# A change to a kernel

A Trainium2 kernel in Tile. Each change is traced through the code before it is run; then its result is given, and at the end why.

## The inputs

From the reference program:

~~~python
D_MODEL = 2048
BATCH = 1
SEQ = 512
DEPTH = 1
CONV_WIDTH = 3
CONV_GROUPS = 8
D_CONV = D_MODEL // 2
HGRN_HEADS = 8
HGRN_DK = 128
HGRN_DV = (D_MODEL // 2) // HGRN_HEADS
D_HGRN_K = HGRN_HEADS * HGRN_DK
D_HGRN_V = HGRN_HEADS * HGRN_DV
CHUNK = 64
D_FF = ((8 * D_MODEL // 3 + 255) // 256) * 256
N_MOD = 6
EPS = 1e-6
SPLITS = (D_CONV, D_CONV, D_CONV, D_HGRN_K, D_HGRN_K, D_HGRN_V, D_HGRN_V, D_MODEL, D_MODEL)
D_IN = sum(SPLITS)
kernel_name = "hybrid_conv_hgrn2_gated_merge_block"
_drawn_inputs = setup_inputs
def setup_inputs(seed: int = 0) -> dict:
    key = jax.random.key(seed)
    ks = jax.random.split(key, 20)
    def nrm(k, shape, fan_in):
        return jax.random.normal(k, shape, jnp.float32) * (fan_in ** -0.5)
    def gain(k, shape):
        return 1.0 + 0.02 * jax.random.normal(k, shape, jnp.float32)
    return {
        "x": jax.random.normal(ks[0], (BATCH, SEQ, D_MODEL), jnp.float32),
        "c": jax.random.normal(ks[1], (BATCH, D_MODEL), jnp.float32),
        "w_ada": nrm(ks[2], (DEPTH, D_MODEL, N_MOD * D_MODEL), D_MODEL) * 0.5,
        "b_ada": 0.02 * jax.random.normal(ks[3], (DEPTH, N_MOD * D_MODEL), jnp.float32),
        "norm_mix_g": gain(ks[4], (DEPTH, D_MODEL)),
        "w_in": nrm(ks[5], (DEPTH, D_MODEL, D_IN), D_MODEL),
        "conv_w": nrm(ks[6], (DEPTH, CONV_WIDTH, D_CONV), CONV_WIDTH),
        "lb_param": jax.random.normal(ks[7], (DEPTH + 1, D_HGRN_K), jnp.float32),
        "gnorm_g": gain(ks[8], (DEPTH, HGRN_DV)),
        "w_conv_out": nrm(ks[9], (DEPTH, D_CONV, D_MODEL), D_CONV),
        "w_hgrn_out": nrm(ks[10], (DEPTH, D_HGRN_V, D_MODEL), D_HGRN_V),
        "w_o": nrm(ks[11], (DEPTH, D_MODEL, D_MODEL), D_MODEL),
        "norm_ffn_g": gain(ks[12], (DEPTH, D_MODEL)),
        "w_ffn_gate": nrm(ks[13], (DEPTH, D_MODEL, D_FF), D_MODEL),
        "w_ffn_up": nrm(ks[14], (DEPTH, D_MODEL, D_FF), D_MODEL),
        "w_ffn_down": nrm(ks[15], (DEPTH, D_FF, D_MODEL), D_FF),
        "norm_final_g": gain(ks[16], (D_MODEL,)),
    }
def setup_inputs(seed=0):
    import zlib
    import numpy as np
    out = dict(_drawn_inputs(seed))
    spreads = {}
    factors = {'norm_mix_g': 7.437,
     'lb_param': 21.726,
     'gnorm_g': 200.0,
     'norm_ffn_g': 64.0,
     'norm_final_g': 24.111}
    for name, (base, spread) in spreads.items():
        noise = np.random.default_rng([zlib.crc32(name.encode()), seed]).standard_normal(out[name].shape)
        drawn = base * np.exp(spread * noise) if base else spread * noise
        out[name] = __import__('jax').numpy.asarray(drawn.astype(out[name].dtype))
    for name, factor in factors.items():
        out[name] = (out[name] * factor).astype(out[name].dtype)
    return out
~~~

## The kernel

This version passes the check below.

~~~python
from contextlib import ExitStack
import concourse.bass as bass
import concourse.tile as tile
from concourse import mybir
from concourse._compat import with_exitstack
F32 = mybir.dt.float32
F32R = mybir.dt.float32r
U32 = mybir.dt.uint32
AF = mybir.ActivationFunctionType
ALU = mybir.AluOpType
P = 128
T = 512
D = 2048
KC = 16
EPS = 1e-6
LEVELS = (32, 16, 8, 4, 2, 1)
NLV = len(LEVELS) + 1
LOOK = 2
COL_C = 0
COL_B = 16
COL_GM = 112
COL_GF = 128
COL_GL = 144
COL_GN = 160
COL_LB = 161
COL_CW = 177
NCOL = 201
GUARD_T = 2.0 ** -32
GUARD_A = 2.0 ** 64 - 2.0 ** 40
GUARD_C = -64.0 * 0.6931471805599453 / GUARD_A
@with_exitstack
def hybrid_block_kernel(ctx: ExitStack, tc: tile.TileContext, xt, cols, wam, war, win, wco, who, wo, wg, wu, wd,
                        cf, out):
    nc = tc.nc
    cp = ctx.enter_context(tc.tile_pool(name="const", bufs=1))
    ap_ = ctx.enter_context(tc.tile_pool(name="act", bufs=37))
    wp = ctx.enter_context(tc.tile_pool(name="wts", bufs=3))
    mm_ps = ctx.enter_context(tc.tile_pool(name="mmps", bufs=3, space=bass.MemoryType.PSUM))
    ax_ps = ctx.enter_context(tc.tile_pool(name="axps", bufs=2, space=bass.MemoryType.PSUM))
    cnt = [0]
    def nm(s):
        cnt[0] += 1
        return f"{s}{cnt[0]}"
    def act(dt=F32, shape=(P, 2, T)):
        return ap_.tile(list(shape), dt, tag="act", name=nm("a"))
    def aux(shape=(P, T)):
        return ax_ps.tile(list(shape), F32, tag="aux", name=nm("x"))
    def mmt(shape=(P, 2, T)):
        return mm_ps.tile(list(shape), F32, tag="mm", name=nm("m"))
    V, S, G, TE = nc.vector, nc.scalar, nc.gpsimd, nc.tensor
    cfs = cp.tile([P, 768 + 64 * NLV], F32, name="cfs")
    col = cp.tile([P, NCOL], F32, name="col")
    nc.sync.dma_start(col, cols)
    nc.sync.dma_start(cfs, cf)
    ident = cfs[:, 0:128]
    ones = cfs[:, 128:256]
    rmask = cfs[:, 256:768]
    cms = cfs[:, 768:768 + 64 * NLV].bitcast(U32).rearrange("p (l j) -> p l j", j=64)
    csil = cp.tile([P, KC], F32, name="csil")
    modc = cp.tile([P, 96], F32, name="modc")
    lbc = cp.tile([P, 64], F32, name="lbc")
    smat = cp.tile([P, 2, 4, P], F32, name="smat")
    rowt = cp.tile([P, T], F32, name="rowt")
    epsc = cp.tile([P, 1], F32, name="epsc")
    G.memset(epsc, EPS)
    G.memset(smat, 0.0)
    def flat(t):
        return t.rearrange("p a b -> p (a b)")
    wlist = []
    wstate = {"dma": 0, "prep": 0, "use": 0, "raw": {}, "hl": {}}
    def w_dma():
        i = wstate["dma"]
        if i >= len(wlist):
            return
        raw = wp.tile([P, 1024], F32, tag="raw", name=nm("wr"))
        nc.sync.dma_start(raw, wlist[i])
        wstate["raw"][i] = raw
        wstate["dma"] = i + 1
    def w_prep():
        i = wstate["prep"]
        if i >= len(wlist):
            return
        while wstate["dma"] <= i:
            w_dma()
        raw = wstate["raw"].pop(i)
        hi = wp.tile([P, 4, 256], F32R, tag="hi", name=nm("wh"))
        lo = wp.tile([P, 4, 256], F32R, tag="lo", name=nm("wl"))
        S.copy(flat(hi), raw)
        V.tensor_tensor(flat(lo), raw, flat(hi).bitcast(F32), op=ALU.subtract)
        wstate["hl"][i] = (hi, lo)
        wstate["prep"] = i + 1
    def next_w(look=LOOK):
        i = wstate["use"]
        while wstate["prep"] <= min(i + look, len(wlist) - 1):
            w_prep()
        while wstate["dma"] <= min(i + look + 1, len(wlist) - 1):
            w_dma()
        wstate["use"] = i + 1
        return wstate["hl"].pop(i)
    background = []
    def bg(n=1):
        for _ in range(n):
            while background:
                try:
                    next(background[0])
                    break
                except StopIteration:
                    background.pop(0)
    def drain():
        while background:
            bg()
    def split(src, eng=None):
        hi, lo = act(F32R), act(F32R)
        S.copy(flat(hi), flat(src))
        V.tensor_tensor(flat(lo), flat(src), flat(hi).bitcast(F32), op=ALU.subtract)
        return hi, lo
    def kslice(pairs, kc):
        hi, lo = pairs[kc // 2]
        return hi[:, kc % 2, :], lo[:, kc % 2, :]
    def mm3(ps, w, kc, n, a, first, last):
        hi, lo = w
        ah, al = a
        wh = hi[:, kc, n * P:(n + 1) * P]
        wl = lo[:, kc, n * P:(n + 1) * P]
        TE.matmul(ps, wh, ah, start=first, stop=False)
        TE.matmul(ps, wh, al, start=False, stop=False)
        TE.matmul(ps, wl, ah, start=False, stop=last)
    def proj(pairs, nkq, k0=0, nbg=1):
        ps = mmt()
        for kq in range(nkq):
            w = next_w()
            for kc in range(4):
                a = kslice(pairs, k0 + kq * 4 + kc)
                for n in range(2):
                    mm3(ps[:, n, :], w, kc, n, a, kq == 0 and kc == 0, kq == nkq - 1 and kc == 3)
            bg(nbg)
        return ps
    def rstd(ps, n):
        t = act()
        V_in = t[:, 0, :]
        S.activation(V_in, ps, AF.Sqrt, bias=epsc, scale=1.0 / n)
        V.reciprocal(t[:, 1, :], V_in)
        return t[:, 1, :]
    def bc2(a):
        return a.unsqueeze(1).to_broadcast([P, 2, T])
    def winblk(j):
        return [win[j, kq] for kq in range(4)]
    for kq in range(4):
        for j in (12, 16, 24):
            wlist.append(win[j, kq])
    for hp in range(4):
        if hp:
            wlist.extend(winblk(12 + hp) + winblk(16 + hp) + winblk(24 + hp))
        wlist.extend(winblk(20 + hp))
    for j in range(8):
        wlist.extend(winblk(36 + j))
    for j in range(8):
        wlist.extend([who[j, kq] for kq in range(2)])
    for j in range(4):
        wlist.extend(winblk(4 + j) + winblk(8 + j) + winblk(j))
    for j in range(8):
        wlist.extend(winblk(28 + j) + [wco[j, kq] for kq in range(2)])
    for j in range(8):
        wlist.extend([wo[j, kq] for kq in range(4)])
    FG = (3, 3, 2, 2, 1)
    g0 = 0
    for g in FG:
        for hpair in range(2 * g0, 2 * (g0 + g)):
            wlist.extend([wg[hpair, kq] for kq in range(4)])
            wlist.extend([wu[hpair, kq] for kq in range(4)])
        for j in range(8):
            wlist.extend([wd[j, kq] for kq in range(g0, g0 + g)])
        g0 += g
    S.activation(csil, col[:, COL_C:COL_C + KC], AF.Silu)
    c32 = act()
    c32v = flat(c32)[:, 0:KC * 32].rearrange("p (k m) -> p k m", m=32)
    V.tensor_copy(c32v, csil.unsqueeze(2).to_broadcast([P, KC, 32]))
    xn = []
    ms = aux()
    for j in range(8):
        xp = act()
        nc.sync.dma_start(xp, xt[j])
        sq = act()
        S.activation(flat(sq), flat(xp), AF.Square)
        for n in range(2):
            TE.matmul(ms, ones, sq[:, n, :], start=(j == 0 and n == 0), stop=(j == 7 and n == 1))
        xn.append(xp)
    rs = rstd(ms, D)
    for j in range(8):
        V.tensor_tensor(xn[j], xn[j], bc2(rs), op=ALU.mult)
    h = []
    pq, pf, pg = mmt(), mmt(), mmt()
    wq = None
    for n in range(KC):
        aps = aux()
        for kq in range(4):
            wt = act()
            nc.sync.dma_start(flat(wt), wam[n, kq])
            wv = flat(wt).rearrange("p (k n) -> p k n", k=4)
            for k in range(4):
                TE.matmul(aps[32 * k:32 * k + 32, 0:256], c32v[:, kq * 4 + k, :], wv[:, k, :],
                          start=(kq == 0), stop=(kq == 3), skip_group_check=True)
        arow = act()
        ar = flat(arow)[:, 0:256]
        S.copy(ar, aps[:, 0:256])
        tps = aux()
        for i in range(2):
            TE.transpose(tps[:, i * P:(i + 1) * P], ar[:, i * P:(i + 1) * P], ident)
        scol = cp.tile([P, 6], F32, name=nm("scol"), tag="scol", bufs=3)
        V.tensor_reduce(scol[:, 0:2], tps[:, 0:256].rearrange("p (i q r) -> p i q r", q=4, r=32)[:, :, :, 0],
                        axis=mybir.AxisListType.X, op=ALU.add)
        V.tensor_scalar(scol[:, 2:3], scol[:, 0:1], col[:, COL_B + 16 + n:COL_B + 17 + n], 1.0, op0=ALU.add, op1=ALU.add)
        V.tensor_tensor(scol[:, 3:4], scol[:, 2:3], col[:, COL_GM + n:COL_GM + n + 1], op=ALU.mult)
        V.tensor_tensor(scol[:, 4:5], scol[:, 1:2], col[:, COL_B + n:COL_B + n + 1], op=ALU.add)
        j, e = n // 2, n % 2
        if e == 0:
            hh, hl = act(F32R), act(F32R)
            h.append((hh, hl))
        V.tensor_scalar(xn[j][:, e, :], xn[j][:, e, :], scol[:, 3:4], scol[:, 4:5], op0=ALU.mult, op1=ALU.add)
        S.copy(hh[:, e, :], xn[j][:, e, :])
        V.tensor_tensor(hl[:, e, :], xn[j][:, e, :], hh[:, e, :].bitcast(F32), op=ALU.subtract)
        if n % 4 == 0:
            wq = [next_w(0) for _ in range(3)]
        for w, ps in zip(wq, (pq, pf, pg)):
            for m in range(2):
                mm3(ps[:, m, :], w, n % 4, m, kslice(h, n), n == 0, n == KC - 1)
    lt = lbc[:, 0:8]
    V.tensor_tensor(lt, col[:, COL_LB:COL_LB + 8], col[:, COL_LB + 8:COL_LB + 16], op=ALU.max)
    V.tensor_tensor(lbc[:, 8:16], col[:, COL_LB:COL_LB + 8], lt, op=ALU.subtract)
    V.tensor_tensor(lbc[:, 16:24], col[:, COL_LB + 8:COL_LB + 16], lt, op=ALU.subtract)
    S.activation(lbc[:, 8:24], lbc[:, 8:24], AF.Exp)
    V.tensor_tensor(lbc[:, 24:32], lbc[:, 8:16], lbc[:, 16:24], op=ALU.add)
    V.reciprocal(lbc[:, 32:40], lbc[:, 24:32])
    lbv = lbc[:, 40:48]
    olb = lbc[:, 48:56]
    V.tensor_tensor(lbv, lbc[:, 8:16], lbc[:, 32:40], op=ALU.mult)
    V.tensor_scalar(olb, lbv, -1.0, 1.0, op0=ALU.mult, op1=ALU.add)
    def vproj():
        ps = mmt((P, 4, 256))
        for kq in range(4):
            hi, lo = next_w()
            for kc in range(4):
                ah, al = kslice(h, kq * 4 + kc)
                f, l = kq == 0 and kc == 0, kq == 3 and kc == 3
                for t in range(4):
                    ts_ = slice(t * P, (t + 1) * P)
                    TE.matmul(ps[:, t, :], ah[:, ts_], hi[:, kc, :], start=f and t % 2 == 0, stop=False, skip_group_check=True)
                    TE.matmul(ps[:, t, :], al[:, ts_], hi[:, kc, :], start=False, stop=False, skip_group_check=True)
                    TE.matmul(ps[:, t, :], ah[:, ts_], lo[:, kc, :], start=False, stop=l, skip_group_check=True)
            bg()
        return ps
    def evac_qfg(hp, pq, pf, pg):
        E = act()
        S.activation(flat(E), flat(pf), AF.Exp, scale=-1.0)
        q = act()
        S.activation(flat(q), flat(pq), AF.Silu)
        sg = act()
        S.activation(flat(sg), flat(pg), AF.Silu)
        return q, E, sg
    def evac_v(ps):
        v = act(F32, (P, 4, 256))
        S.copy(flat(v), flat(ps))
        return v
    o_t = []
    def core(hp, q, E, sg, v):
        V.tensor_scalar(flat(E), flat(E), 2.0 ** 120, 1.0, op0=ALU.min, op1=ALU.add)
        yield
        f = act()
        for e in range(2):
            V.reciprocal(f[:, e, :], E[:, e, :])
            yield
        for e in range(2):
            hd = 2 * hp + e
            V.tensor_scalar(f[:, e, :], f[:, e, :], olb[:, hd:hd + 1], lbv[:, hd:hd + 1], op0=ALU.mult, op1=ALU.add)
        a = act()
        V.tensor_scalar(flat(a), flat(f), GUARD_T, GUARD_A, op0=ALU.is_lt, op1=ALU.mult)
        lf = act()
        V.scalar_tensor_tensor(flat(lf), flat(a), 1.0, flat(f), op0=ALU.add, op1=ALU.mult)
        S.activation(flat(lf), flat(lf), AF.Ln)
        V.scalar_tensor_tensor(flat(lf), flat(a), GUARD_C, flat(lf), op0=ALU.mult, op1=ALU.add)
        k = f
        V.tensor_scalar(flat(k), flat(f), -1.0, 1.0, op0=ALU.mult, op1=ALU.add)
        yield
        L = act()
        for e in range(2):
            V.tensor_tensor_scan(L[:, e, :], rmask, lf[:, e, :], 0.0, op0=ALU.mult, op1=ALU.add)
        yield
        for li in range(0, NLV, 2):
            xs = []
            for lv in range(li, min(li + 2, NLV)):
                if lv == NLV - 1:
                    xs.append((k, q))
                    continue
                m = LEVELS[lv]
                nb = 1024 // (2 * m)
                X = act()
                Lv = flat(L).rearrange("p (b j) -> p b j", j=2 * m)
                Xv = flat(X).rearrange("p (b j) -> p b j", j=2 * m)
                kv = flat(k).rearrange("p (b j) -> p b j", j=2 * m)
                qv = flat(q).rearrange("p (b j) -> p b j", j=2 * m)
                ref = Lv[:, :, m - 1:m].to_broadcast([P, nb, m])
                V.tensor_tensor(Xv[:, :, 0:m], ref, Lv[:, :, 0:m], op=ALU.subtract)
                V.tensor_tensor(Xv[:, :, m:2 * m], Lv[:, :, m:2 * m], ref, op=ALU.subtract)
                S.activation(flat(X), flat(X), AF.Exp)
                V.tensor_tensor(Xv[:, :, 0:m], Xv[:, :, 0:m], kv[:, :, 0:m], op=ALU.mult)
                V.tensor_tensor(Xv[:, :, m:2 * m], Xv[:, :, m:2 * m], qv[:, :, m:2 * m], op=ALU.mult)
                xs.append((X, X))
                yield
            for e in range(2):
                sp = aux((P, 2, 4, 64))
                for i, (xa, xb) in enumerate(xs):
                    for c in range(8):
                        pr = 64 * (c % 2)
                        tt = slice(c * 64, c * 64 + 64)
                        TE.matmul(sp[pr:pr + 64, i, c // 2, :], xa[:, e, tt], xb[:, e, tt], start=True, stop=True,
                                  skip_group_check=True)
                for i in range(len(xs)):
                    for pr in (0, 64):
                        V.copy_predicated(smat[pr:pr + 64, e, :, pr:pr + 64],
                                          cms[pr:pr + 64, li + i, :].unsqueeze(1).to_broadcast([64, 4, 64]),
                                          sp[pr:pr + 64, i, :, :])
                yield
        EA = act()
        S.activation(flat(EA), flat(L), AF.Exp)
        EB = act()
        Lc = flat(L).rearrange("p (c j) -> p c j", j=64)
        EBc = flat(EB).rearrange("p (c j) -> p c j", j=64)
        V.tensor_tensor(EBc, Lc[:, :, 63:64].to_broadcast([P, 16, 64]), Lc, op=ALU.subtract)
        S.activation(flat(EB), flat(EB), AF.Exp)
        gl = cp.tile([P, 24], F32, name=nm("gl"), tag="gl", bufs=2)
        EAc = flat(EA).rearrange("p (c j) -> p c j", j=64)
        EAd = flat(EA).rearrange("p (c z j) -> p c z j", z=2, j=64)
        V.tensor_copy(gl[:, 0:16], EAc[:, :, 63])
        glv = gl[:, 0:16].rearrange("p (c z) -> p c z", z=2)
        V.tensor_tensor(gl[:, 16:24], glv[:, :, 0], glv[:, :, 1], op=ALU.mult)
        V.tensor_tensor(flat(EA), flat(EA), flat(q), op=ALU.mult)
        V.tensor_tensor(flat(EB), flat(EB), flat(k), op=ALU.mult)
        yield
        for e in range(2):
            sp = aux((P, 4, 64))
            for c in range(4):
                TE.matmul(sp[0:64, c, :], EB[:, e, c * 128:c * 128 + 64], EA[:, e, c * 128 + 64:c * 128 + 128],
                          start=True, stop=True, skip_group_check=True)
            S.copy(smat[0:64, e, :, 64:128], sp[0:64, :, :])
        yield
        EBd = flat(EB).rearrange("p (c z j) -> p c z j", z=2, j=64)
        V.tensor_tensor(EAd[:, :, 1, :], EAd[:, :, 1, :], glv[:, :, 0:1].to_broadcast([P, 8, 64]), op=ALU.mult)
        V.tensor_tensor(EBd[:, :, 0, :], EBd[:, :, 0, :], glv[:, :, 1:2].to_broadcast([P, 8, 64]), op=ALU.mult)
        yield
        kT = act(F32, (P, 2, 3, P))
        st = act(F32, (P, 2, 3, P))
        for e in range(2):
            tp = aux((P, 3, P))
            for c in range(3):
                TE.transpose(tp[:, c, :], EB[:, e, c * P:(c + 1) * P], ident)
            S.copy(kT[:, e, :, :], tp)
        yield
        for e in range(2):
            kvp = aux((P, 3, P))
            for c in range(3):
                TE.matmul(kvp[:, c, :], kT[:, e, c, :], v[:, c, e * P:(e + 1) * P], start=True, stop=True)
            V.tensor_copy(st[:, e, 0, :], kvp[:, 0, :])
            for c in (1, 2):
                V.scalar_tensor_tensor(st[:, e, c, :], st[:, e, c - 1, :], gl[:, 16 + 4 * e + c:17 + 4 * e + c],
                                       kvp[:, c, :], op0=ALU.mult, op1=ALU.add)
        yield
        ot = act()
        for e in range(2):
            op = aux((P, 4, P))
            for c in range(4):
                TE.matmul(op[:, c, :], v[:, c, e * P:(e + 1) * P], smat[:, e, c, :], start=True, stop=(c == 0))
                if c:
                    TE.matmul(op[:, c, :], st[:, e, c - 1, :], EA[:, e, c * P:(c + 1) * P], start=False, stop=True)
            V.tensor_copy(ot[:, e, :], op.rearrange("p c j -> p (c j)"))
            yield
        sq = act()
        S.activation(flat(sq), flat(ot), AF.Square)
        for e in range(2):
            mp = aux()
            TE.matmul(mp, ones, sq[:, e, :], start=True, stop=True)
            r = rstd(mp, P)
            V.scalar_tensor_tensor(ot[:, e, :], ot[:, e, :], col[:, COL_GN:COL_GN + 1], r, op0=ALU.mult, op1=ALU.mult)
            yield
        V.tensor_tensor(flat(ot), flat(ot), flat(sg), op=ALU.mult)
        o_t[hp] = split(ot)
        yield
    for hp in range(4):
        o_t.append(None)
        if hp:
            pq = proj(h, 4)
            pf = proj(h, 4)
            pg = proj(h, 4)
        qeg = evac_qfg(hp, pq, pf, pg)
        v = evac_v(vproj())
        drain()
        background.append(core(hp, *qeg, v))
    mods_done = [0]
    def mods():
        for md in range(4):
            for b in range(4):
                acc = act(F32, (P, T))
                for s in range(8):
                    wt = wp.tile([P, 2, T], F32, tag="wm", name=nm("wm"), bufs=2)
                    nc.sync.dma_start(flat(wt), war[md * 4 + b, s])
                    for z in range(2):
                        kc = 2 * s + z
                        sc = csil[:, kc:kc + 1]
                        if kc == 0:
                            V.tensor_scalar(acc, wt[:, z, :], sc, None, op0=ALU.mult)
                        else:
                            V.scalar_tensor_tensor(acc, wt[:, z, :], sc, acc, op0=ALU.mult, op1=ALU.add)
                    yield
                rp = aux()
                TE.matmul(rp[32 * b:32 * b + 32, :], ones[:, 0:32], acc, start=True, stop=True)
                S.copy(rowt[32 * b:32 * b + 32, :], rp[32 * b:32 * b + 32, :])
            tp = aux((P, 4, P))
            for j in range(4):
                TE.transpose(tp[:, j, :], rowt[:, j * P:(j + 1) * P], ident)
            c0 = 32 + 16 * md
            V.tensor_tensor(modc[:, c0:c0 + 16].rearrange("p (b j) -> p b j", j=4),
                            tp.rearrange("p j (b r) -> p b j r", r=32)[:, :, :, 0],
                            col[:, COL_B + c0:COL_B + c0 + 16].rearrange("p (b j) -> p b j", j=4), op=ALU.add)
        V.tensor_scalar(modc[:, 64:80], modc[:, 64:80], 1.0, None, op0=ALU.add)
        V.tensor_tensor(modc[:, 64:80], modc[:, 64:80], col[:, COL_GF:COL_GF + 16], op=ALU.mult)
    m_t = []
    for j in range(8):
        ps = proj(h, 4, nbg=2)
        m = act()
        S.activation(flat(m), flat(ps), AF.Sigmoid)
        m_t.append(m)
    drain()
    background.append(mods())
    for j in range(8):
        ps = proj(o_t, 2)
        V.tensor_tensor(flat(m_t[j]), flat(m_t[j]), flat(ps), op=ALU.mult)
    u = []
    for j in range(4):
        ps = proj(h, 4)
        ac = act()
        S.copy(flat(ac), flat(ps))
        ps = proj(h, 4)
        V.tensor_tensor(flat(ac), flat(ac), flat(ps), op=ALU.mult)
        y = act()
        for e in range(2):
            cw = [col[:, COL_CW + 8 * t + 2 * j + e:COL_CW + 8 * t + 2 * j + e + 1] for t in range(3)]
            V.tensor_scalar(y[:, e, :], ac[:, e, :], cw[2], None, op0=ALU.mult)
            for t in (1, 0):
                d = 2 - t
                V.scalar_tensor_tensor(y[:, e, d:T], ac[:, e, 0:T - d], cw[t], y[:, e, d:T], op0=ALU.mult, op1=ALU.add)
        ps = proj(h, 4)
        V.tensor_tensor(flat(y), flat(y), flat(ps), op=ALU.mult)
        u.append(split(y))
    mg = [None] * 8
    NOW = 2
    for j in range(8):
        ps = proj(h, 4)
        sa = act()
        S.activation(flat(sa), flat(ps), AF.Sigmoid)
        if j == 7:
            for i in range(NOW, 7):
                mg[i] = split(m_t[i])
        ps = proj(u, 2)
        V.tensor_tensor(flat(sa), flat(sa), flat(ps), op=ALU.mult)
        V.tensor_tensor(flat(m_t[j]), flat(m_t[j]), flat(sa), op=ALU.add)
        if j < NOW or j == 7:
            mg[j] = split(m_t[j])
    def stats_add(accs, src):
        sq = act()
        S.activation(flat(sq), flat(src), AF.Square)
        if accs[0] is None:
            accs[0] = sq
        else:
            V.tensor_tensor(flat(accs[0]), flat(accs[0]), flat(sq), op=ALU.add)
    def stats_fin(accs):
        mp = aux()
        for n in range(2):
            TE.matmul(mp, ones, accs[0][:, n, :], start=(n == 0), stop=(n == 1))
        return rstd(mp, D)
    x1 = []
    accs = [None]
    for j in range(8):
        xp = act()
        nc.sync.dma_start(xp, xt[j])
        ps = proj(mg, 4)
        if j == 0:
            drain()
        for e in range(2):
            n = 2 * j + e
            V.scalar_tensor_tensor(xp[:, e, :], ps[:, e, :], modc[:, 32 + n:33 + n], xp[:, e, :], op0=ALU.mult, op1=ALU.add)
        stats_add(accs, xp)
        x1.append(xp)
    rs = stats_fin(accs)
    h2 = []
    for j in range(8):
        hf = act()
        for e in range(2):
            n = 2 * j + e
            V.scalar_tensor_tensor(hf[:, e, :], x1[j][:, e, :], modc[:, 64 + n:65 + n], rs, op0=ALU.mult, op1=ALU.mult)
            V.tensor_scalar(hf[:, e, :], hf[:, e, :], modc[:, 48 + n:49 + n], None, op0=ALU.add)
        h2.append(split(hf))
    g0 = 0
    accs = [None]
    for gi, g in enumerate(FG):
        hid = []
        for hpair in range(2 * g):
            ps = proj(h2, 4)
            sg = act()
            S.activation(flat(sg), flat(ps), AF.Silu)
            ps = proj(h2, 4)
            V.tensor_tensor(flat(sg), flat(sg), flat(ps), op=ALU.mult)
            hid.append(split(sg))
        for j in range(8):
            ps = proj(hid, g)
            for e in range(2):
                n = 2 * j + e
                V.scalar_tensor_tensor(x1[j][:, e, :], ps[:, e, :], modc[:, 80 + n:81 + n], x1[j][:, e, :],
                                       op0=ALU.mult, op1=ALU.add)
            if gi == len(FG) - 1:
                stats_add(accs, x1[j])
        g0 += g
    rs = stats_fin(accs)
    for j in range(8):
        for e in range(2):
            n = 2 * j + e
            V.scalar_tensor_tensor(x1[j][:, e, :], x1[j][:, e, :], col[:, COL_GL + n:COL_GL + n + 1], rs,
                                   op0=ALU.mult, op1=ALU.mult)
        nc.sync.dma_start(out[j], x1[j])
def _layout(inputs):
    import numpy as np
    def colm(v):
        return np.asarray(v).reshape(-1, P).T
    def wtile(w, n=256, k=4):
        K, N = w.shape
        r = w.reshape(K // (P * k), k, P, N // n, n).transpose(3, 0, 2, 1, 4)
        return np.ascontiguousarray(r).reshape(N // n, K // (P * k), P, k * n)
    g = {k: np.asarray(v) for k, v in inputs.items()}
    x = g["x"][0]
    a = {}
    a["xt"] = np.ascontiguousarray(x.T.reshape(8, 2, P, T).transpose(0, 2, 1, 3))
    a["cols"] = np.ascontiguousarray(np.concatenate(
        [colm(g["c"]), colm(g["b_ada"][0]), colm(g["norm_mix_g"][0]), colm(g["norm_ffn_g"][0]),
         colm(g["norm_final_g"]), colm(g["gnorm_g"][0]), colm(g["lb_param"][0]), colm(g["lb_param"][1]),
         colm(g["conv_w"][0])], axis=1))
    wa = g["w_ada"][0]
    sc = wa[:, D:2 * D].reshape(D, KC, P)
    sh = wa[:, 0:D].reshape(D, KC, P)
    a["wam"] = wtile(np.concatenate([sc, sh], axis=2).reshape(D, 2 * D))
    a["war"] = wtile(wa[:, 2 * D:], n=T, k=2)
    a["win"] = wtile(g["w_in"][0])
    a["wco"] = wtile(g["w_conv_out"][0])
    a["who"] = wtile(g["w_hgrn_out"][0])
    a["wo"] = wtile(g["w_o"][0])
    a["wg"] = wtile(g["w_ffn_gate"][0])
    a["wu"] = wtile(g["w_ffn_up"][0])
    a["wd"] = wtile(g["w_ffn_down"][0])
    cf = np.zeros((P, 768 + 64 * NLV), np.float32)
    cf[:, 0:128] = np.eye(P)
    cf[:, 128:256] = 1.0
    cf[:, 256:768] = (np.arange(T) % 64 != 0).astype(np.float32)[None]
    s = (np.arange(P) % 64)[:, None]
    t = np.arange(64)[None]
    for i, m in enumerate(LEVELS):
        cf[:, 768 + 64 * i:832 + 64 * i] = (s // (2 * m) == t // (2 * m)) & (s % (2 * m) < m) & (t % (2 * m) >= m)
    cf[:, 768 + 64 * (NLV - 1):] = s == t
    a["cf"] = cf
    return a
def kernel(**inputs):
    import numpy as _np
    import concourse.bacc as _bacc
    import concourse.tile as _tile
    from concourse import mybir as _mybir
    from concourse.bass_utils import run_bass_kernel_spmd as _run
    nc = _bacc.Bacc("TRN2", target_bir_lowering=False, num_devices=1)
    arrays, args = {}, []
    for name, a in _layout(inputs).items():
        a = _np.ascontiguousarray(a)
        arrays[f"in_{name}_dram"] = a
        args.append(nc.dram_tensor(f"in_{name}_dram", a.shape, _mybir.dt.from_np(a.dtype), kind="ExternalInput").ap())
    args.append(nc.dram_tensor("out_0_dram", (8, P, 2, T), F32, kind="ExternalOutput").ap())
    with _tile.TileContext(nc) as tc:
        hybrid_block_kernel(tc, *args)
    r = _run(nc, [arrays], core_ids=[0])
    o = _np.asarray(r.results[0]["out_0_dram"])
    return _np.ascontiguousarray(o.transpose(0, 2, 1, 3).reshape(D, T).T).reshape(1, T, D)
~~~

## The check

Each version is built for the chip and then run in the instruction-level simulator with its race detector on. The run must end, and the outputs must be finite and agree with the reference within bounds. A version can fail by a data race, a semaphore race, a deadlock, NaN or inf, wrong values, a read of memory that it has not written, or a refusal by the build. The simulator fills memory that was never written with NaN and refuses most reads of bytes that still belong to an earlier tile. Tile gives a tile its slot at its first write; tiles of one tag take their slots in the order in which the code first writes them, while other ready work may be reordered; a deadlock over slots is found when the kernel is built. The race detector takes semaphore waits and drains, with what follows from them, as order. Queue order serves between TensorE's matmuls and transposes, except in the row-tile case below; on another engine it does not order a compute instruction's write after an earlier compute instruction's read, whatever the distance. It also counts as data races, when nothing orders them, two engines on one PSUM bank and 32-partition quadrant, reads included; two matmuls from different row tiles of one tiling mode into one bank and quadrant; and two Pool instructions in which different Q7 cores both read or both write the same 16 partitions, the cores being counted from each operand's start partition. A wait on an engine's compute instruction covers its earlier compute instructions. Most reads of SBUF or PSUM bytes last written under another tensor's name are refused, padding included.

## Change 1, to the kernel above

~~~diff
--- before.py
+++ after.py
@@ -67,6 +67,7 @@
     def flat(t):
         return t.rearrange("p a b -> p (a b)")
     wlist = []
+    held = set()
     wstate = {"dma": 0, "prep": 0, "use": 0, "raw": {}, "hl": {}}
     def w_dma():
         i = wstate["dma"]
@@ -83,8 +84,11 @@
         while wstate["dma"] <= i:
             w_dma()
         raw = wstate["raw"].pop(i)
-        hi = wp.tile([P, 4, 256], F32R, tag="hi", name=nm("wh"))
-        lo = wp.tile([P, 4, 256], F32R, tag="lo", name=nm("wl"))
+        if i in held:
+            hi, lo = act(F32R, (P, 4, 256)), act(F32R, (P, 4, 256))
+        else:
+            hi = wp.tile([P, 4, 256], F32R, tag="hi", name=nm("wh"))
+            lo = wp.tile([P, 4, 256], F32R, tag="lo", name=nm("wl"))
         S.copy(flat(hi), raw)
         V.tensor_tensor(flat(lo), raw, flat(hi).bitcast(F32), op=ALU.subtract)
         wstate["hl"][i] = (hi, lo)
@@ -117,9 +121,11 @@
     def kslice(pairs, kc):
         hi, lo = pairs[kc // 2]
         return hi[:, kc % 2, :], lo[:, kc % 2, :]
-    def mm3(ps, w, kc, n, a, first, last):
+    ALL = slice(0, T)
+    HALF = (slice(0, T // 2), slice(T // 2, T))
+    def mm3(ps, w, kc, n, a, first, last, tok=ALL):
         hi, lo = w
-        ah, al = a
+        ah, al = a[0][:, tok], a[1][:, tok]
         wh = hi[:, kc, n * P:(n + 1) * P]
         wl = lo[:, kc, n * P:(n + 1) * P]
         TE.matmul(ps, wh, ah, start=first, stop=False)
@@ -135,11 +141,20 @@
                     mm3(ps[:, n, :], w, kc, n, a, kq == 0 and kc == 0, kq == nkq - 1 and kc == 3)
             bg(nbg)
         return ps
-    def rstd(ps, n):
-        t = act()
-        V_in = t[:, 0, :]
-        S.activation(V_in, ps, AF.Sqrt, bias=epsc, scale=1.0 / n)
-        V.reciprocal(t[:, 1, :], V_in)
+    def proj_tok(pairs, ws, tok):
+        ps = mmt()
+        last = len(ws) - 1
+        for kq, w in enumerate(ws):
+            for kc in range(4):
+                a = kslice(pairs, kq * 4 + kc)
+                for n in range(2):
+                    mm3(ps[:, n, tok], w, kc, n, a, kq == 0 and kc == 0, kq == last and kc == 3, tok)
+        return ps
+    def rstd(ps, n, t=None, tok=ALL):
+        if t is None:
+            t = act()
+        S.activation(t[:, 0, tok], ps, AF.Sqrt, bias=epsc, scale=1.0 / n)
+        V.reciprocal(t[:, 1, tok], t[:, 0, tok])
         return t[:, 1, :]
     def bc2(a):
         return a.unsqueeze(1).to_broadcast([P, 2, T])
@@ -147,6 +162,8 @@
         return [win[j, kq] for kq in range(4)]
     for kq in range(4):
         for j in (12, 16, 24):
+            if kq % 2:
+                held.add(len(wlist))
             wlist.append(win[j, kq])
     for hp in range(4):
         if hp:
@@ -161,14 +178,20 @@
     for j in range(8):
         wlist.extend(winblk(28 + j) + [wco[j, kq] for kq in range(2)])
     for j in range(8):
+        if j == 7:
+            held.update(range(len(wlist), len(wlist) + 4))
         wlist.extend([wo[j, kq] for kq in range(4)])
     FG = (3, 3, 2, 2, 1)
     g0 = 0
     for g in FG:
         for hpair in range(2 * g0, 2 * (g0 + g)):
+            if hpair == 0:
+                held.update(range(len(wlist), len(wlist) + 4))
             wlist.extend([wg[hpair, kq] for kq in range(4)])
             wlist.extend([wu[hpair, kq] for kq in range(4)])
         for j in range(8):
+            if g0 == 10:
+                held.update(range(len(wlist), len(wlist) + g))
             wlist.extend([wd[j, kq] for kq in range(g0, g0 + g)])
         g0 += g
     S.activation(csil, col[:, COL_C:COL_C + KC], AF.Silu)
@@ -176,22 +199,22 @@
     c32v = flat(c32)[:, 0:KC * 32].rearrange("p (k m) -> p k m", m=32)
     V.tensor_copy(c32v, csil.unsqueeze(2).to_broadcast([P, KC, 32]))
     xn = []
-    ms = aux()
+    accx = None
     for j in range(8):
         xp = act()
         nc.sync.dma_start(xp, xt[j])
         sq = act()
         S.activation(flat(sq), flat(xp), AF.Square)
-        for n in range(2):
-            TE.matmul(ms, ones, sq[:, n, :], start=(j == 0 and n == 0), stop=(j == 7 and n == 1))
+        if accx is None:
+            accx = sq
+        else:
+            V.tensor_tensor(flat(accx), flat(accx), flat(sq), op=ALU.add)
         xn.append(xp)
+    ms = aux()
+    for n in range(2):
+        TE.matmul(ms, ones, accx[:, n, :], start=(n == 0), stop=(n == 1))
     rs = rstd(ms, D)
-    for j in range(8):
-        V.tensor_tensor(xn[j], xn[j], bc2(rs), op=ALU.mult)
-    h = []
-    pq, pf, pg = mmt(), mmt(), mmt()
-    wq = None
-    for n in range(KC):
+    def mods_mm(n):
         aps = aux()
         for kq in range(4):
             wt = act()
@@ -200,12 +223,13 @@
             for k in range(4):
                 TE.matmul(aps[32 * k:32 * k + 32, 0:256], c32v[:, kq * 4 + k, :], wv[:, k, :],
                           start=(kq == 0), stop=(kq == 3), skip_group_check=True)
-        arow = act()
-        ar = flat(arow)[:, 0:256]
-        S.copy(ar, aps[:, 0:256])
+        arow = cp.tile([P, 256], F32, name=nm("arow"), tag="arow", bufs=2)
+        S.copy(arow, aps[:, 0:256])
+        return arow
+    def mods_h(n, arow):
         tps = aux()
         for i in range(2):
-            TE.transpose(tps[:, i * P:(i + 1) * P], ar[:, i * P:(i + 1) * P], ident)
+            TE.transpose(tps[:, i * P:(i + 1) * P], arow[:, i * P:(i + 1) * P], ident)
         scol = cp.tile([P, 6], F32, name=nm("scol"), tag="scol", bufs=3)
         V.tensor_reduce(scol[:, 0:2], tps[:, 0:256].rearrange("p (i q r) -> p i q r", q=4, r=32)[:, :, :, 0],
                         axis=mybir.AxisListType.X, op=ALU.add)
@@ -214,14 +238,23 @@
         V.tensor_tensor(scol[:, 4:5], scol[:, 1:2], col[:, COL_B + n:COL_B + n + 1], op=ALU.add)
         j, e = n // 2, n % 2
         if e == 0:
-            hh, hl = act(F32R), act(F32R)
-            h.append((hh, hl))
+            V.tensor_tensor(xn[j], xn[j], bc2(rs), op=ALU.mult)
+            h.append((act(F32R), act(F32R)))
+        hh, hl = h[j]
         V.tensor_scalar(xn[j][:, e, :], xn[j][:, e, :], scol[:, 3:4], scol[:, 4:5], op0=ALU.mult, op1=ALU.add)
         S.copy(hh[:, e, :], xn[j][:, e, :])
         V.tensor_tensor(hl[:, e, :], xn[j][:, e, :], hh[:, e, :].bitcast(F32), op=ALU.subtract)
+    h = []
+    pq, pf, pg = mmt(), mmt(), mmt()
+    wq = None
+    mods_h(0, mods_mm(0))
+    for n in range(KC):
         if n % 4 == 0:
             wq = [next_w(0) for _ in range(3)]
-        for w, ps in zip(wq, (pq, pf, pg)):
+        arow = mods_mm(n + 1) if n + 1 < KC else None
+        for i, (w, ps) in enumerate(zip(wq, (pq, pf, pg))):
+            if i == 1 and arow is not None:
+                mods_h(n + 1, arow)
             for m in range(2):
                 mm3(ps[:, m, :], w, n % 4, m, kslice(h, n), n == 0, n == KC - 1)
     lt = lbc[:, 0:8]
@@ -464,67 +497,97 @@
         V.tensor_tensor(flat(m_t[j]), flat(m_t[j]), flat(sa), op=ALU.add)
         if j < NOW or j == 7:
             mg[j] = split(m_t[j])
-    def stats_add(accs, src):
-        sq = act()
-        S.activation(flat(sq), flat(src), AF.Square)
-        if accs[0] is None:
-            accs[0] = sq
+    def evac_x1(j, ps, gcol, tok, accs, first):
+        xp = x1[j]
+        for e in range(2):
+            n = gcol + 2 * j + e
+            V.scalar_tensor_tensor(xp[:, e, tok], ps[:, e, tok], modc[:, n:n + 1], xp[:, e, tok], op0=ALU.mult, op1=ALU.add)
+        if accs is None:
+            return
+        if first:
+            S.activation(accs[:, :, tok], xp[:, :, tok], AF.Square)
         else:
-            V.tensor_tensor(flat(accs[0]), flat(accs[0]), flat(sq), op=ALU.add)
-    def stats_fin(accs):
+            sq = act()
+            S.activation(sq[:, :, tok], xp[:, :, tok], AF.Square)
+            V.tensor_tensor(accs[:, :, tok], accs[:, :, tok], sq[:, :, tok], op=ALU.add)
+    def stats_fin(accs, rt, tok):
         mp = aux()
         for n in range(2):
-            TE.matmul(mp, ones, accs[0][:, n, :], start=(n == 0), stop=(n == 1))
-        return rstd(mp, D)
+            TE.matmul(mp[:, tok], ones, accs[:, n, tok], start=(n == 0), stop=(n == 1))
+        return rstd(mp[:, tok], D, rt, tok)
+    def h2_tile(j, tok, rs):
+        if len(h2) <= j:
+            h2.append((act(F32R), act(F32R)))
+        hi, lo = h2[j]
+        y = act()
+        for e in range(2):
+            n = 2 * j + e
+            V.scalar_tensor_tensor(y[:, e, tok], x1[j][:, e, tok], modc[:, 64 + n:65 + n], rs[:, tok],
+                                   op0=ALU.mult, op1=ALU.mult)
+            S.activation(hi[:, e, tok], y[:, e, tok], AF.Identity, bias=modc[:, 48 + n:49 + n])
+            V.scalar_tensor_tensor(lo[:, e, tok], y[:, e, tok], modc[:, 48 + n:49 + n], hi[:, e, tok].bitcast(F32),
+                                   op0=ALU.add, op1=ALU.subtract)
     x1 = []
-    accs = [None]
+    accs = None
+    rt = act()
+    h2 = []
     for j in range(8):
         xp = act()
         nc.sync.dma_start(xp, xt[j])
-        ps = proj(mg, 4)
+        x1.append(xp)
         if j == 0:
-            drain()
-        for e in range(2):
-            n = 2 * j + e
-            V.scalar_tensor_tensor(xp[:, e, :], ps[:, e, :], modc[:, 32 + n:33 + n], xp[:, e, :], op0=ALU.mult, op1=ALU.add)
-        stats_add(accs, xp)
-        x1.append(xp)
-    rs = stats_fin(accs)
-    h2 = []
-    for j in range(8):
-        hf = act()
-        for e in range(2):
-            n = 2 * j + e
-            V.scalar_tensor_tensor(hf[:, e, :], x1[j][:, e, :], modc[:, 64 + n:65 + n], rs, op0=ALU.mult, op1=ALU.mult)
-            V.tensor_scalar(hf[:, e, :], hf[:, e, :], modc[:, 48 + n:49 + n], None, op0=ALU.add)
-        h2.append(split(hf))
+            accs = act()
+        if j < 7:
+            ps = proj(mg, 4)
+            if j == 0:
+                drain()
+            evac_x1(j, ps, 32, ALL, accs, j == 0)
+    ws = [next_w() for _ in range(4)]
+    psA = proj_tok(mg, ws, HALF[0])
+    psB = proj_tok(mg, ws, HALF[1])
+    evac_x1(7, psA, 32, HALF[0], accs, False)
+    rs = stats_fin(accs, rt, HALF[0])
+    for j in range(8):
+        h2_tile(j, HALF[0], rs)
+    ws = [next_w() for _ in range(4)]
+    gA = proj_tok(h2, ws, HALF[0])
+    evac_x1(7, psB, 32, HALF[1], accs, False)
+    rs = stats_fin(accs, rt, HALF[1])
+    for j in range(8):
+        h2_tile(j, HALF[1], rs)
+    gB = proj_tok(h2, ws, HALF[1])
     g0 = 0
-    accs = [None]
     for gi, g in enumerate(FG):
         hid = []
         for hpair in range(2 * g):
-            ps = proj(h2, 4)
             sg = act()
-            S.activation(flat(sg), flat(ps), AF.Silu)
+            if gi == 0 and hpair == 0:
+                S.activation(sg[:, :, HALF[0]], gA[:, :, HALF[0]], AF.Silu)
+                S.activation(sg[:, :, HALF[1]], gB[:, :, HALF[1]], AF.Silu)
+            else:
+                ps = proj(h2, 4)
+                S.activation(flat(sg), flat(ps), AF.Silu)
             ps = proj(h2, 4)
             V.tensor_tensor(flat(sg), flat(sg), flat(ps), op=ALU.mult)
             hid.append(split(sg))
-        for j in range(8):
-            ps = proj(hid, g)
-            for e in range(2):
-                n = 2 * j + e
-                V.scalar_tensor_tensor(x1[j][:, e, :], ps[:, e, :], modc[:, 80 + n:81 + n], x1[j][:, e, :],
-                                       op0=ALU.mult, op1=ALU.add)
-            if gi == len(FG) - 1:
-                stats_add(accs, x1[j])
+        if gi < len(FG) - 1:
+            for j in range(8):
+                evac_x1(j, proj(hid, g), 80, ALL, None, False)
+        else:
+            ws = [[next_w() for _ in range(g)] for j in range(8)]
+            accs = act()
+            for tok in HALF:
+                for j in range(8):
+                    evac_x1(j, proj_tok(hid, ws[j], tok), 80, tok, accs, j == 0)
+                rs = stats_fin(accs, rt, tok)
+                for j in range(8):
+                    ob = act()
+                    for e in range(2):
+                        n = 2 * j + e
+                        V.scalar_tensor_tensor(ob[:, e, tok], x1[j][:, e, tok], col[:, COL_GL + n:COL_GL + n + 1],
+                                               rs[:, tok], op0=ALU.mult, op1=ALU.mult)
+                    nc.sync.dma_start(out[j][:, :, tok], ob[:, :, tok])
         g0 += g
-    rs = stats_fin(accs)
-    for j in range(8):
-        for e in range(2):
-            n = 2 * j + e
-            V.scalar_tensor_tensor(x1[j][:, e, :], x1[j][:, e, :], col[:, COL_GL + n:COL_GL + n + 1], rs,
-                                   op0=ALU.mult, op1=ALU.mult)
-        nc.sync.dma_start(out[j], x1[j])
 def _layout(inputs):
     import numpy as np
     def colm(v):
~~~

### Trace

**1. Hunks in order.**
- `held` set; `w_prep` gives held weights two `act` tiles instead of the `hi`/`lo` tags.
- `mm3` takes `tok`. `proj_tok` is new and writes half of the tokens into its own `mm` tile. `rstd` takes an optional tile `t`.
- Held indices: the first 12 weights with odd kq; wo j=7 (4 weights); wg hpair 0 (4); the last group's wd (8 of 1).
- Input statistics: squares are summed on Vector into `accx`, then two matmuls follow.
- adaLN loop: `mods_mm`/`mods_h` run one step ahead; new tag `arow`, `[P,256]`, 2 bufs, in pool const.
- The wo, h2 and FFN stages are split by token halves, with a single `rt` tile for both statistics. The last group stores through `ob`.

**2. SBUF bytes per partition.** act: 37 × 4096 = 151552. wts: raw 3, hi 3, lo 3, wm 2, so 11 × 4096 = 45056. const, padded to 32: cfs 4864, col 832, csil 64, modc 384, lbc 256, smat 4096, rowt 2048, epsc 32, scol 96, gl 192, arow 2048, together 14912. The total is 211520. Of 224 KiB less 16 KiB of DMA scratch, about 208 KiB remain. The sum fits by about 1,300. PSUM: mm 3 × 2 banks and aux 2 × 1 bank make 8.

**3. The adaLN pipeline.** Is h[n] written before its matmuls read it? `mods_h(0, mods_mm(0))` runs before the loop. At n=0, `mods_mm(1)` comes first, then pq's mm3, then `mods_h(1)`, then pf and pg. At n=7, `mods_h(8)` does the `bc2(rs)` multiply of xn[4] and appends pair 4, while `kslice(h, 7)` reads pair 3. At n=15 `arow` is None and pair 7 is complete from `mods_h(15)`. Each xn[j] is multiplied by rs once, at e==0. This closes on `h.append((act(F32R), act(F32R)))` preceding `hh, hl = h[j]`.

The aux tiles: `aps` is released by the S.copy to `arow`, `tps` by the reduce, so two slots rotate. `arow` is written in full, 256 columns, before the transposes.

**4. Act slots in that phase.** At n=12: c32 1, rs 1, xn and h at most 8 + 16, held 6. That is 32, and the wt tiles rotate through the other five. The held tiles of n=4 are released by the matmuls of n=7. No cycle appears.

**5. `accx`.** It is sq of j=0, updated in place by Vector, then read by two matmuls. The sum is the same quantity as before, over both e halves. The values hold.

**6. Token halves in PSUM.** `ps[:, n, tok]` lies in bank n of its own tile, since T × 4 = 2048 bytes. The Trainium skill's PSUM page says `first_mm` clears the bits of the whole 2 KiB bank; here each bank holds only one group per tile, as psA and psB are separate tiles. `evac_x1` reads only `ps[:, e, tok]`, the written half. `mp[:, tok]` is likewise written before `rstd(mp[:, tok], ...)`. No unwritten bytes are read.

**7. Statistics and h2 values.** `accs` is filled for ALL by j=0 (`first`), then added for j=1..6, then by halves for j=7. h2 hi is Identity(y + bias) and lo is (y + bias) − hi, the same split. Columns 32, 48, 64 and 80 match the earlier ones, and `drain()` precedes the first modc read. The values are right.

**8. Act slots around wo j=7.** Four `next_w()` calls hold 8 tiles for wo, and look-ahead 2 prepares wg 0 and 1, which are held too: 4 tiles. Live: mg 16, x1 8, accs 1, 8, 4, making 37. Then `sq` in `evac_x1(7, psA, ...)` is the 38th. Can it ever get a slot? The psB matmuls come before it in the code, need only mg and the wo weights, and have an `mm` slot of the three. When they finish, mg and wo free 24 slots. So sq is merely late.

After that: x1 8, accs 1, rt 1, h2 16, wg 8 = 34, plus y or sq. `gB` takes psA's released `mm` slot. This stage gets through.

**9. Act slots in FFN group 0.** FG[0] = 3, so six hpairs, each leaving a pair in `hid`. The wg held tiles are gone after gB and the old accs after its second stats_fin. What stays:
- x1: 8, updated by every group.
- h2: 16, read again by `proj(h2, 4)` of groups 1 to 4.
- rt: 1. It is first written in the wo-stage stats_fin and accessed again by `rs = stats_fin(accs, rt, tok)` in the last group. A tile's release depends on all its accessors, so it stays for the entire FFN.

That base is 25. hpair 0: sg, hi and lo make 28, falling to 27 when sg goes. hpair 3 starts from 31 and peaks at 34. hpair 5 starts with hid at 10 tiles, so 35. `sg` makes 36, and `hi` in `split(sg)` makes 37. `lo` needs a 38th.

**10. Can anything free a slot for that lo?** sg is read by the instruction `V.tensor_tensor(flat(lo), flat(src), ...)` that writes lo itself. hi is read there and by the down projection. The ten hid tiles wait for `proj(hid, g)`; its last kq reads `hid[5]`, lo included, and j=7 of it reads every pair. h2 is needed by group 1, whose sg and hid first writes come after this lo in the tag's order. x1 is needed to the end, and rt until the last group. Nothing is releasable without lo.

The count checks against the earlier code: there `rs` came from its own act tile, last read while h2 was built, so the peak was 8 + 16 + 10 + 3 = 37, exactly `bufs=37`. The persistent rt adds the one too many.

**11. The remaining places.** The last group (g=1) has x1 8, h2 16, rt 1, hid 4 and held wd 16, but h2 is releasable after its last projection. It is not reached. The output stores name disjoint halves.

**12. Weighing.** Space fits, and no race or wrong value was found in the new halves. The slot cycle at the sixth `hid` pair of group 0 does not depend on timing and should be found while the kernel is scheduled. The forecast is a deadlock over the `act` tag.

Verdict before the run: it deadlocks (chance of passing: 4 in 100).

### Result

The version deadlocked.

~~~text
DeadlockException: Deadlock detected!
Tile a1570_12255 (needed by I-12257, InstTensorTensor from kernel.py::119) is waiting for a slot of tag 'act' of pool 'act' (bufs=37); all of that tag's slots are held by a1217_9319, a1218_9320, a1255_9530, a1270_9658, a1285_9786, a1300_9914, a1315_10042, a1330_10170, a1345_10298, a1362_10528, a1363_10529, a1365_10537, a1366_10538, a1368_10546, a1369_10547, a1371_10555, a1372_10556, a1374_10564, a1375_10565, a1377_10573, a1378_10574, a1380_10582, a1381_10583, a1383_10591, a1384_10592, a1424_11009, a1425_11010, a1453_11258, a1454_11259, a1482_11507, a1483_11508, a1511_11756, a1512_11757, a1540_ [cut]
Tile wh1595_12475 (needed by I-12477, InstTensorCopy from kernel.py::92) is waiting for a slot of tag 'hi' of pool 'wts' (bufs=3); all of that tag's slots are held by wh1572_12259, wh1582_12352, wh1592_12445.
Tile wr1604_12542 (needed by I-12543, InstDMACopy from kernel.py::77) is waiting for a slot of tag 'raw' of pool 'wts' (bufs=3); all of that tag's slots are held by wr1594_12449, wr1597_12479, wr1600_12509.
If the tiles on a line above must be live at the same time, raise bufs= for their tag or give some of them another tag.
  line 643, in kernel: with _tile.TileContext(nc) as tc:
~~~

## Trying a fix

Steps 9 and 10 found this: a1570 is that `lo` at line 119, and a1217, first in the `act` line before its cut, is the `rt` held over. The last group needs its own `rt`, so the first is released after h2.

~~~diff
--- before.py
+++ after.py
@@ -577,4 +577,5 @@
             ws = [[next_w() for _ in range(g)] for j in range(8)]
             accs = act()
+            rt = act()
             for tok in HALF:
                 for j in range(8):
~~~

After gB, x1 8 and h2 16 stay, so the sixth pair peaks at 24 + 10 + 3 = 37, exactly `bufs=37`, with nothing spare. In the last group h2 is releasable before the remaining held wd tiles are needed: x1 8, hid 4, wd 16, accs and the new `rt` make 30, leaving seven for sq and ob. SBUF is unchanged. What remains is a fault in the half-token tail, hidden so far because the build stopped. Chance of passing: 85 in 100.

The patched version passed the check.

The pass confirms that a second `rt` in the last group removes the deadlock, and that the half-token tail hid no fault the check finds; the patched version was not run on a chip. The patch cures the fault. It gives up only the single statistics tile. Counted as in steps 9 and 10 but without the old `rt`, groups 0 and 1 (three kq each) peak at exactly 37 `act` tiles, so the tag has nothing spare there.

## Why change 1 failed

The rule: a pool tile holds its slot until all its accessors are done, so the tiles of one tag that must be live together must fit in its `bufs`. Before the change `rstd` took a fresh tile at each call, and that of the wo stage was last read while h2 was built. Its slot was therefore back before the first FFN group filled the tag.

On a chip. The build stops while the instructions are being ordered, so no program exists and nothing reaches a chip.

The trace in hindsight. The forecast was right, and by the real cause. Steps 9 and 10 decided it, the comparison with the earlier code's peak included.

Step 4's 32 holds only as an upper bound. At n=12 only xn[6] and xn[7] remain and h has seven pairs, so the live tiles are 1 + 1 + 2 + 14 + 6 = 24, and thirteen slots, not five, are left to the wt tiles. The conclusion that no cycle forms there stands.

The pass of the patched version bears out step 2's tight space sum, step 8's claim that the wo stage gets through, and the values and races that steps 3 and 5 to 7 followed.

To carry over. When a change lets one pool tile be reused by a much later stage, add its slot to the peak of every stage between, most of all where the passing code already filled that tag's `bufs` exactly.
